# A change to a kernel

A Trainium2 kernel in Tile. Each change is traced through the code before it is run; then its result is given, and at the end why.

## The inputs

From the reference program:

~~~python
D_MODEL = 2048
BATCH = 1
SEQ = 256
DEPTH = 2
N_A_LAYERS = DEPTH // 2
N_B_LAYERS = DEPTH - N_A_LAYERS
RMS_EPS = 1e-6
ROPE_BASE = 10000.0
RET_HEADS = 8
RET_QK_DIM = D_MODEL // RET_HEADS
RET_V_DIM = 2 * D_MODEL // RET_HEADS
RET_CHUNK = 128
MLA_HEADS = D_MODEL // 128
MLA_NOPE_DIM = 128
MLA_ROPE_DIM = 64
MLA_V_DIM = 128
MLA_KV_RANK = 512
MLA_Q_RANK = 3 * MLA_KV_RANK
ATTN_BLOCK = 128
D_FF = 4 * D_MODEL
kernel_name = "yoco_retention_mla_hybrid"
_drawn_inputs = setup_inputs
def setup_inputs(seed: int = 0) -> dict:
    key = jax.random.key(seed)
    ks = jax.random.split(key, 24)
    f32 = jnp.float32
    out_gain = (2.0 * DEPTH) ** -0.5
    def w(k, shape, fan_in, gain=1.0):
        return jax.random.normal(k, shape, f32) * (gain * fan_in ** -0.5)
    def g(k, shape):
        return 1.0 + 0.02 * jax.random.normal(k, shape, f32)
    nA, nB = N_A_LAYERS, N_B_LAYERS
    ret_in_width = 2 * RET_HEADS * RET_QK_DIM + 2 * RET_HEADS * RET_V_DIM
    x = jax.random.normal(ks[0], (BATCH, SEQ, D_MODEL), f32)
    offset = jax.random.randint(ks[1], (BATCH, 1), 0, 1024, dtype=jnp.int32)
    positions = offset + jnp.arange(SEQ, dtype=jnp.int32)[None, :]
    return {
        "x": x,
        "positions": positions,
        "norm_mix": g(ks[2], (DEPTH, D_MODEL)),
        "norm_mlp": g(ks[3], (DEPTH, D_MODEL)),
        "ret_w_in": w(ks[4], (nA, D_MODEL, ret_in_width), D_MODEL),
        "ret_w_out": w(ks[5], (nA, RET_HEADS * RET_V_DIM, D_MODEL), RET_HEADS * RET_V_DIM, out_gain),
        "kv_norm_in": g(ks[6], (D_MODEL,)),
        "mla_w_kv_down": w(ks[7], (D_MODEL, MLA_KV_RANK + MLA_ROPE_DIM), D_MODEL),
        "mla_kv_norm": g(ks[8], (MLA_KV_RANK,)),
        "mla_w_kv_up": w(ks[9], (MLA_KV_RANK, MLA_HEADS * (MLA_NOPE_DIM + MLA_V_DIM)), MLA_KV_RANK),
        "mla_k_nope_norm": g(ks[10], (MLA_NOPE_DIM,)),
        "mla_k_pe_norm": g(ks[11], (MLA_ROPE_DIM,)),
        "mla_w_dq": w(ks[12], (nB, D_MODEL, MLA_Q_RANK), D_MODEL),
        "mla_q_norm": g(ks[13], (nB, MLA_Q_RANK)),
        "mla_w_uq": w(ks[14], (nB, MLA_Q_RANK, MLA_HEADS * (MLA_NOPE_DIM + MLA_ROPE_DIM)), MLA_Q_RANK),
        "mla_q_nope_norm": g(ks[15], (nB, MLA_NOPE_DIM)),
        "mla_q_pe_norm": g(ks[16], (nB, MLA_ROPE_DIM)),
        "mla_w_o": w(ks[17], (nB, MLA_HEADS * MLA_V_DIM, D_MODEL), MLA_HEADS * MLA_V_DIM, out_gain),
        "mlp_w1": w(ks[18], (DEPTH, D_MODEL, D_FF), D_MODEL),
        "mlp_w2": w(ks[19], (DEPTH, D_FF, D_MODEL), D_FF, out_gain),
    }
def setup_inputs(seed=0):
    import zlib
    import numpy as np
    out = dict(_drawn_inputs(seed))
    spreads = {}
    factors = {'norm_mix': 4.4,
     'norm_mlp': 3.551,
     'kv_norm_in': 8.0,
     'mla_kv_norm': 8.0,
     'mla_k_nope_norm': 8.0,
     'mla_k_pe_norm': 8.0,
     'mla_q_norm': 8.0,
     'mla_q_nope_norm': 8.0,
     'mla_q_pe_norm': 8.0}
    for name, (base, spread) in spreads.items():
        noise = np.random.default_rng([zlib.crc32(name.encode()), seed]).standard_normal(out[name].shape)
        drawn = base * np.exp(spread * noise) if base else spread * noise
        out[name] = jnp.asarray(drawn.astype(out[name].dtype))
    for name, factor in factors.items():
        out[name] = (out[name] * factor).astype(out[name].dtype)
    return out
~~~

## The kernel

This version passes the check below. Parts that the changes do not touch are left out, as marked.

~~~python
import itertools
import math
from contextlib import ExitStack
import numpy as np
import concourse.bass as bass
import concourse.tile as tile
from concourse import mybir
from concourse._compat import with_exitstack
F32 = mybir.dt.float32
F32R = mybir.dt.float32r
BF16 = mybir.dt.bfloat16
I32 = mybir.dt.int32
AF = mybir.ActivationFunctionType
ALU = mybir.AluOpType
AX = mybir.AxisListType
PSUM = bass.MemoryType.PSUM
P = 128
NT = 2
class Pairs:
    def __init__(self, tiles, sums, kinds):
        self.tiles, self.sums, self.kinds = tiles, sums, kinds
    def __len__(self):
        n = 0
        while n < len(self.tiles) and (n not in self.kinds or self.sums[n] is not None):
            n += 1
        return n
    def __getitem__(self, i):
        return self.tiles[i], self.sums[i]
S = NT * P
D = 2048
KD = D // P
NB = 4
EPS = 1e-6
RH, RDK, RDV = 8, 256, 512
NOPE, ROPE, MV, KVR, QR = 128, 64, 128, 512, 1536
KV_NBS, Q_NB = (320, 256), 384
GROUPS = (4, 4, 4, 4)
THREE, FOUR, HEAD, QUERY = (3, 5, 7), (1, 3, 5, 7), (2, 4, 5, 7), (4, 5, 7)
PI = math.pi
G_MIX0, G_MLP0, G_KV, G_MIX1, G_MLP1 = 0, 16, 32, 48, 64
G_CKV, G_CQ, G_KN, G_QN, G_ALL = 80, 84, 96, 97, 98
C_INVR, C_INVM, C_MASK, C_ID, C_ALL = 0, 128, 160, 544, 672
MAGIC = 1.5 * 2.0**23
MAGIC_HI = 1.5 * 2.0**35
def _pi_parts():
    two_pi = 2 * PI
    c1 = round(two_pi * 2**9) / 2**9
    c2 = round((two_pi - c1) * 2**23) / 2**23
    return c1, c2, two_pi - c1 - c2
@with_exitstack
def yoco(ctx: ExitStack, tc: tile.TileContext, a):
    nc = tc.nc
    pool = ctx.enter_context(tc.tile_pool(name="sb", bufs=1))
    psum = ctx.enter_context(tc.tile_pool(name="ps", bufs=1, space=PSUM))
    def f2k(shape, name, dtype=F32):
        return pool.tile([P, *shape], dtype, tag="f2k", bufs=14, name=name)
    def small(w, name):
        return pool.tile([P, w], F32, tag="small", bufs=36, name=name)
    def shaped(t, shape):
        v = t[:, : math.prod(shape)]
        return v.rearrange("p (a b) -> p a b", a=shape[0]) if len(shape) == 2 else v
    def bank(tag, shape, name):
        t = psum.tile([P, 512], F32, tag=tag, bufs=4 if tag == "acc" else 2, name=name)
        return shaped(t, shape)
    def two_banks(name):
        return psum.tile([P, 2, 512], F32, tag="at", bufs=1, name=name)
    def act_tile(name, dtype=F32R):
        return pool.tile([P, 2, 2, S], dtype, tag="act", bufs=24, name=name)
    queue = []
    clock, count = [0], itertools.count()
    def later(n, fn, rank=0):
        queue.append((clock[0] + n, rank, next(count), fn))
    def run_first():
        i = min(range(len(queue)), key=lambda i: queue[i][:3])
        queue.pop(i)[3]()
    def tick():
        clock[0] += 1
        while queue and min(q[0] for q in queue) <= clock[0]:
            run_first()
    def need(items, n):
        while len(items) < n:
            run_first()
    gains = pool.tile([P, G_ALL], F32, name="gains")
    cst = pool.tile([P, C_ALL], F32, name="cst")
    pos_i = pool.tile([P, NT], I32, name="pos_i")
    gpe = pool.tile([P, 2 * ROPE], F32, name="gpe")
# ... lines 87 to 89 left out
    neg_half = pool.tile([P, 16], F32, name="neg_half")
# ... lines 91 to 98 left out
    dram = ctx.enter_context(tc.tile_pool(name="dr", bufs=1, space=bass.MemoryType.DRAM))
    x_home = [[dram.tile([P, 512], F32, name=f"xh_{t}_{b}") for b in range(NB)] for t in range(NT)]
    x = [[None] * NB for t in range(NT)]
    def x_tiles(name, first=0):
        def bring(b):
            both = act_tile(f"x_{name}{b}", F32)
            for t in range(NT):
                x[t][b] = both[:, t].rearrange("p i s -> p (i s)")
                nc.gpsimd.dma_start(x[t][b], x_home[t][b])
        for b in range(first, NB):
            later(2 * b, lambda b=b: bring(b))
    def to_home(c, p):
        for j in range(2):
            for t in range(NT):
                for part in c[t][j]:
                    nc.gpsimd.dma_start(x_home[t][2 * p + j], part, accum_op=ALU.add)
    def into_x(done, c, p):
        for j in range(2):
            later(2 * j, lambda j=j: done(2 * p + j, [c[t][j] for t in range(NT)]))
    def gain(col):
        return gains[:, col : col + 1]
    def rstd(total, n, w, name):
        m = small(w, f"{name}_m")
        nc.gpsimd.tensor_scalar(m, total, 1.0 / n, EPS, op0=ALU.mult, op1=ALU.add)
        r = small(w, f"{name}_r")
        nc.gpsimd.tensor_tensor(r, m, neg_half[:, :w], op=ALU.pow)
        return r
    def rstds(total, sizes, name):
        w = total.free_size()
        m, r = small(w, f"{name}_m"), small(w, f"{name}_r")
        view = m.rearrange("p (t i h) -> p t i h", t=NT, i=len(sizes))
        for i, n in enumerate(sizes):
            nc.vector.tensor_scalar(view[:, :, i], total[:, :, i], 1.0 / n, EPS, op0=ALU.mult, op1=ALU.add)
        nc.gpsimd.tensor_tensor(r, m, neg_half[:, :w], op=ALU.pow)
        return r.rearrange("p (t i h) -> p t i h", t=NT, i=len(sizes))
    def square_sum(src, acc, name):
        junk = pool.tile([P, 512], BF16, tag="junk", bufs=1, name=f"{name}_sq")
        nc.scalar.activation(junk[:, : src.free_size()], src, AF.Square, accum_out=acc)
    def split(h, l, src, scale=None):
        if scale is None:
            nc.scalar.copy(h, src)
            nc.vector.tensor_tensor(l, src, h.bitcast(F32), op=ALU.subtract)
        else:
            nc.scalar.activation(h, src, AF.Copy, scale=scale)
            nc.vector.scalar_tensor_tensor(
                l, src, scale, h.bitcast(F32), op0=ALU.mult, op1=ALU.subtract
            )
    def split_act(v, src, scales=(None, None)):
        if scales == (None, None):
            split(v[:, :, 0], v[:, :, 1], src)
        else:
            for j in range(2):
                split(v[:, j, 0], v[:, j, 1], src[:, j], scales[j])
    def transposed(srcs, name):
        tp = bank("tp", [2, S], name)
        for j in range(2):
            for t in range(NT):
                nc.tensor.transpose(tp[:, j, t * P : (t + 1) * P], srcs(t, j), ident)
        return tp
    def stream(w, chunk, cols, name, use, done=None, load=None):
        raw = pool.tile([P, 2048], F32, tag="raw", bufs=4, name=f"{name}_raw")
# ... lines 160 to 164 left out
        for half in range(2):
            wh = pool.tile([P, 1024], F32R, tag="wh", bufs=5, name=f"{name}_wh{half}")
            wl = pool.tile([P, 1024], F32R, tag="wl", bufs=5, name=f"{name}_wl{half}")
# ... lines 168 to 176 left out
    def rows_256(acc, v, wh, wl, nb, first, last):
        for j in range(2):
            rh, rl = (w[:, j * nb : (j + 1) * nb] for w in (wh, wl))
            for t in range(NT):
                ah, al = (v[:, j, i, t * P : (t + 1) * P] for i in range(2))
                nc.tensor.matmul(acc[t], ah, rh, start=first and j == 0, stop=False)
                nc.tensor.matmul(acc[t], ah, rl, start=False, stop=False)
                nc.tensor.matmul(acc[t], al, rh, start=False, stop=last and j == 1)
    def piece(w, chunk, acc, act, g, nk, nb, name, done=None):
        need(act, 2 * g + 2)
        def use(half, wh, wl):
            k2 = 2 * g + half
            rows_256(acc, act[k2], wh, wl, nb, k2 == 0, k2 == nk // 2 - 1)
        stream(w, chunk, 4 * nb, f"{name}{g}", use, done and (lambda: done(acc)))
    def gemm_t(w, chunk0, act, nk, name, done):
        acc = accs(512, name)
        n = nk // 8
        for g in range(n):
            need(act, 4 * g + 4)
            def use(half, wh, wl):
                for j in range(4):
                    k = g * 8 + half * 4 + j
                    a = act[k // 2][:, k % 2]
                    for f in range(2):
                        cols = slice(j * 256 + f * P, j * 256 + (f + 1) * P)
                        def low():
                            nc.tensor.matmul(acc[f][:, 0:S], wl[:, cols], a[:, 0], start=False, stop=False)
                        if k > 0:
                            low()
                        nc.tensor.matmul(
                            acc[f], wh[:, cols], a.rearrange("p i s -> p (i s)"), start=k == 0, stop=k == nk - 1
                        )
                        if k == 0:
                            low()
            stream(w, chunk0 + g, 2048, f"{name}{g}", use, (lambda: done(acc)) if g == n - 1 else None)
    def quad(w, chunk, x, mm, name, by_column=False):
        raw = pool.tile([P, 2048], F32, tag="raw", bufs=4, name=f"{name}_raw")
        nc.sync.dma_start(raw, w[chunk])
        v, more = x
        def a(t, k):
            return [v[:, k, i, t * P : (t + 1) * P] for i in range(2)]
        def s(n):
            return [more[:, n // 2, i, n % 2 * P : (n % 2 + 1) * P] for i in range(2)]
        b = raw.rearrange("p (i n) -> p i n", i=4)
        def parts(src, part):
            n = src.free_size() // 512
            wh, wl = (
                pool.tile([P, 2, 512], F32R, tag=f"w{i}", bufs=5, name=f"{name}_w{i}{part}")[:, :n] for i in "hl"
            )
            split(wh, wl, src)
            return [[i[:, j] for i in (wh, wl)] for j in range(n)]
        if by_column:
            def column(j):
                upper, lower = parts(b[:, 1:3] if j else b[:, 0:4:3], j)
                for t in range(NT):
                    key = f"c{t + 1}{j + 1}"
                    mm(key, a(t, 0), upper)
                    mm(key, a(t, 1), lower)
# ... lines 235 to 262 left out
        mm("c21", a(1, 1), u4)
    def gemm_pair(w, chunk0, act, kinds, name, done, early=None, first_by_column=False):
        made = {}
        total, count = {}, {}
        for seven in kinds:
            for key in ("c11", "c12", "c21"):
                total[key] = total.get(key, 0) + (1 if seven else 2)
            for key in ("p1", "p5", "p6", "p7") if seven else ("c22", "c22"):
                total[key] = total.get(key, 0) + 1
        def get(key):
            if key not in made:
                if key in ("p6", "p7"):
                    both = two_banks(f"{name}_p67")
                    made["p6"], made["p7"] = both[:, 0], both[:, 1]
                else:
                    made[key] = bank("tp" if key[0] == "p" else "acc", [512], f"{name}_{key}")
            return made[key]
        def mm(key, lhs, rhs):
            dst, n = get(key), count.get(key, 0)
            count[key] = n + 1
            (ah, al), (bh, bl) = lhs, rhs
            nc.tensor.matmul(dst, ah, bh, start=n == 0, stop=False)
            nc.tensor.matmul(dst, ah, bl, start=False, stop=False)
            nc.tensor.matmul(dst, al, bh, start=False, stop=n == total[key] - 1)
        rests = []
        for i in range(len(kinds)):
            need(act, i + 1)
            v, more = act[i]
            last = i == len(kinds) - 1
            by_column = first_by_column and i < 2 or early is not None and last
            rest = quad(w, chunk0 + i, (v, more if kinds[i] else None), mm, f"{name}{i}", by_column)
            if by_column:
                rests.append(rest)
                if i == 0:
                    continue
                if not last:
                    tick()
                for rest in rests:
                    rest()
                rests = []
            if early and i + 1 < len(kinds) and kinds[i] and not any(kinds[i + 1 :]):
                queue.append((clock[0] + 1, -3, 0, lambda: early(made)))
            if i == len(kinds) - 1:
                queue.append((clock[0] + 1, -3, 0, lambda: done(made) if early else pair_out(made, name, done)))
            tick()
    def pair_out(c, name, done):
        o = {}
        for key in ("c22", "c12", "c11", "c21", "p1", "p5"):
            o[key] = f2k([512], f"{name}_{key}")
            nc.scalar.copy(o[key], c[key])
        v, u = (f2k([512], f"{name}_{i}") for i in "vu")
        nc.vector.tensor_tensor(v, c["p6"], o["p1"], op=ALU.add)
        nc.vector.tensor_tensor(u, c["p7"], v, op=ALU.add)
        def rest():
            nc.vector.tensor_tensor(v, o["p5"], v, op=ALU.subtract)
            nc.vector.tensor_tensor(o["p5"], o["p5"], u, op=ALU.subtract)
            done([[(o["c11"], o["p1"]), (o["c12"], v)], [(o["c21"], u), (o["c22"], o["p5"])]])
        later(1, rest)
    def summed(c):
        for row in c:
            for block in row:
                nc.vector.tensor_tensor(block[0], block[0], block[1], op=ALU.add)
        return [[block[0] for block in row] for row in c]
    def with_sums(blocks, name):
        blocks = blocks.rearrange("p j (t n) -> p (j t) n", t=NT)
        sums = f2k([4, P], f"{name}_sum")
        nc.vector.tensor_tensor(sums[:, 0:2], blocks[:, 0:2], blocks[:, 1:4:2], op=ALU.subtract)
        nc.vector.tensor_tensor(sums[:, 2], sums[:, 1], blocks[:, 0], op=ALU.subtract)
        nc.vector.tensor_tensor(sums[:, 3], blocks[:, 2], sums[:, 2], op=ALU.add)
        more = act_tile(f"{name}_more")
        split_act(more, sums.rearrange("p (j t) n -> p j (t n)", j=2))
        return more
    def accs(nb, name):
        return [bank("acc", [nb], f"{name}_acc{t}") for t in range(NT)]
    def gemm(w, chunk0, act, nk, nb, name, done):
        acc = accs(nb, name)
        n = nk // 4
        for g in range(n - 1):
            piece(w, chunk0 + g, acc, act, g, nk, nb, name)
        last_piece(w, chunk0, acc, act, nk, nb, name, done)
    def last_piece(w, chunk0, acc, act, nk, nb, name, done):
        g = nk // 4 - 1
        piece(w, chunk0 + g, acc, act, g, nk, nb, name, done)
    def x_block_t(blocks, b, g0s, outs, name, kinds, wait):
        for k2 in range(2):
            tp = transposed(
                lambda t, j: blocks[t][:, (2 * k2 + j) * P : (2 * k2 + j + 1) * P], f"{name}_tp{b}{k2}"
            )
            for g0, out, sums in zip(g0s, outs, kinds):
                scales = [gain(g0 + b * 4 + k2 * 2 + j) for j in range(2)]
                v = act_tile(f"{name}{g0}_{b}{k2}")
                if not sums:
                    split_act(v, tp, scales)
                    out.append(v)
                elif 2 * b + k2 in sums:
                    u = f2k([2, S], f"{name}u_{b}{k2}")
                    for j in range(2):
                        nc.scalar.activation(u[:, j], tp[:, j], AF.Copy, scale=scales[j])
                    split_act(v, u)
                    if wait is None:
                        out.append((v, with_sums(u, f"{name}{g0}_{b}{k2}")))
                        continue
                    out.append([v, None])
                    def sum_up(u=u, pair=out[-1], name=f"{name}{g0}_{b}{k2}"):
                        pair[1] = with_sums(u, name)
                    later(wait + k2, sum_up)
                else:
                    split_act(v, tp, scales)
                    out.append((v, None))
    def x_rstd(ss, name):
        r = []
        for t in range(NT):
            tot = small(1, f"{name}_tot{t}")
            nc.vector.reduce_sum(tot, ss[t], axis=AX.X)
            r.append(rstd(tot, D, 1, f"{name}{t}"))
        return r
    def add_to_x(acc, b, ss, name):
        for t in range(NT):
            for part in acc[t] if isinstance(acc[t], tuple) else (acc[t],):
                nc.vector.tensor_tensor(x[t][b], part, x[t][b], op=ALU.add)
            if ss is not None:
                square_sum(x[t][b], ss[t][:, b : b + 1], f"{name}_{t}{b}")
    def into_next(ss, g0s, outs, r, name, kinds, wait=None):
        def done(b, acc):
            add_to_x(acc, b, ss, name)
            blocks = [x[t][b] for t in range(NT)]
            for t in range(NT):
                nc.gpsimd.dma_start(x_home[t][b], blocks[t])
            later(1, lambda: x_block_t(blocks, b, g0s, outs, name, kinds, wait))
            if b == NB - 1:
                r.extend(x_rstd(ss, name))
        return done
    c1, c2, c3 = _pi_parts()
    pos_f = pool.tile([P, NT], F32, name="pos_f")
    def sincos(inv, w, name, pos_f=pos_f):
        n = NT * w
        def f2k(shape, name):
            return shaped(act_tile(name, F32).rearrange("p j i s -> p (j i s)"), shape)
        ang = f2k([NT, w], f"{name}_ang")
        for t in range(NT):
            nc.gpsimd.tensor_scalar(ang[:, t], inv, pos_f[:, t : t + 1], None, op0=ALU.mult)
        flat = ang.rearrange("p t w -> p (t w)")
        k = f2k([2, n], f"{name}_k")
        for i in range(2):
            nc.gpsimd.tensor_scalar(k[:, i], flat, 1 / (2 * PI), 0.25 * i, op0=ALU.mult, op1=ALU.add)
        nc.gpsimd.tensor_scalar(k, k, MAGIC, -MAGIC, op0=ALU.add, op1=ALU.add)
        kh = f2k([2, n], f"{name}_kh")
        nc.gpsimd.tensor_scalar(kh, k, MAGIC_HI, -MAGIC_HI, op0=ALU.add, op1=ALU.add)
        kl = f2k([2, n], f"{name}_kl")
        nc.gpsimd.tensor_tensor(kl, k, kh, op=ALU.subtract)
        r = f2k([2, n], f"{name}_rr")
        both = flat.unsqueeze(1).to_broadcast([P, 2, n])
        part = f2k([2, n], f"{name}_part")
        def less(dst, src, kk, c):
            nc.gpsimd.tensor_scalar(part, kk, c, None, op0=ALU.mult)
            nc.gpsimd.tensor_tensor(dst, src, part, op=ALU.subtract)
        less(r, both, kh, c1)
        for kk, c in ((kl, c1), (kh, c2), (kl, c2), (k, c3)):
            less(r, r, kk, c)
        nc.gpsimd.tensor_scalar(r[:, 1], r[:, 1], PI / 2, None, op0=ALU.add)
        nc.gpsimd.tensor_scalar(k, r, 1 / (2 * PI), MAGIC, op0=ALU.mult, op1=ALU.add)
        nc.gpsimd.tensor_scalar(k, k, -MAGIC, None, op0=ALU.add)
        for c in (c1, c2 + c3):
            less(r, r, k, c)
        lim = 3.1415925
        nc.gpsimd.tensor_scalar(r, r, lim, -lim, op0=ALU.min, op1=ALU.max)
        def finish(zero, late=None):
            sc = f2k([2, n], f"{name}_sc")
            if late is not None:
                nc.scalar.copy(sc[:, 0, 0:1], late)
            nc.scalar.activation(sc, r, AF.Sin, bias=zero)
            return sc.rearrange("p i (t w) -> p i t w", t=NT)
        return finish
    scale = (NOPE + ROPE) ** -0.5
    rope_tab = pool.tile([P, 2, S], F32, name="rope_tab")
    pe_tabs = [[pool.tile([P, 2, ROPE], F32, name=f"petab{t}{i}") for i in range(2)] for t in range(NT)]
    gqn = pool.tile([P, 1], F32, name="gqn")
    def mla_tables():
        sm = mla_sc[0](no_turn[0])
        for t in range(NT):
            for i, s in ((0, 1.0), (1, scale)):
                tab = pe_tabs[t][i]
                g = gpe[:, i * ROPE : (i + 1) * ROPE]
                for half in range(2):
                    cols = slice(half * 32, half * 32 + 32)
                    other = slice(32 - half * 32, 64 - half * 32)
                    nc.vector.scalar_tensor_tensor(
                        tab[:, 0, cols], sm[:, 1, t], s, g[:, cols], op0=ALU.mult, op1=ALU.mult
                    )
                    nc.vector.scalar_tensor_tensor(
                        tab[:, 1, cols], sm[:, 0, t], s * (2 * half - 1), g[:, other], op0=ALU.mult, op1=ALU.mult
                    )
    def ret_tables():
        nc.gpsimd.tensor_copy(pos_f, pos_i)
        ret_sc.append(sincos(cst[:, C_INVR : C_INVR + 128], 128, "tr"))
    def scale_tables():
        r0.extend(x_rstd(ss0, "n0"))
        zero = small(1, "no_turn")
        nc.gpsimd.tensor_scalar(zero, r0[1], 0.0, None, op0=ALU.mult)
        no_turn.append(zero)
        sc = ret_sc[0](zero, first_u[0][:, 0, 0:1])
        scaled = f2k([2, NT, P], "tr_scaled")
        for t in range(NT):
            nc.vector.tensor_scalar(scaled[:, :, t], sc[:, :, t], r0[t], None, op0=ALU.mult)
        def turn():
            nc.scalar.copy(rope_tab, transposed(lambda t, j: scaled[:, j, t], "tr_tp"))
        later(2, turn)
    act0, sums0, r0, ret_sc, mla_sc, no_turn, first_u = [], [], [], [], [], [], []
    def first_inputs(c, weights=None):
        t = f2k([2, S], f"x0t_{c}")
        if c:
            nc.sync.dma_start(t, a["xt"][:, 2 * c : 2 * c + 2, :])
        else:
            for j in range(2):
                nc.sync.dma_start(t[:, j], a["xt"][:, j, :])
                weights(512 * j, 512 * (j + 1))
        v = act_tile(f"a0_{c}")
        split_act(v, t, [gain(G_MIX0 + 2 * c + j) for j in range(2)])
        act0.append(v)
        sums0.append(None)
        if c in HEAD:
            def again():
                t = f2k([2, S], f"x0s_{c}")
                nc.sync.dma_start(t, a["xt"][:, 2 * c : 2 * c + 2, :])
                def sum_up():
                    for j in range(2):
                        nc.scalar.activation(t[:, j], t[:, j], AF.Copy, scale=gain(G_MIX0 + 2 * c + j))
                    sums0[c] = with_sums(t, f"a0s_{c}")
                later(2, sum_up)
            later({2: 22, 4: 10, 5: 10, 7: 12}[c], again)
    ss0 = [small(NB, f"ss0_{t}") for t in range(NT)]
    def x_in(t, b):
        return a["x"][t * P : (t + 1) * P, b * 512 : (b + 1) * 512]
    def load_x(b):
        for t in range(NT):
            x0 = f2k([512], f"x0_{t}{b}")
            nc.sync.dma_start(x0, x_in(t, b))
            square_sum(x0, ss0[t][:, b : b + 1], f"n0_{t}{b}")
    def load_home(b):
        for t in range(NT):
            x0 = f2k([512], f"xh_{t}{b}")
            nc.sync.dma_start(x0, x_in(t, b))
            later(1, lambda t=t, x0=x0: nc.gpsimd.dma_start(x_home[t][b], x0))
    def start(c, raw):
        def weights(lo, hi):
            nc.sync.dma_start(raw[:, lo:hi], a["ret_w_gv0"][c][:, lo:hi])
        if c == 0:
            first_inputs(c, weights)
            weights(1024, 1536)
            weights(1536, 2048)
        else:
            weights(0, 1024)
            first_inputs(c)
            weights(1024, 2048)
        if c == 1:
            nc.sync.dma_start(pos_i, a["pos"])
            nc.sync.dma_start(cst[:, :C_MASK], a["cst"][:, :C_MASK])
        if c == 2:
            ret_tables()
        if c == 3:
            nc.sync.dma_start(cst[:, C_MASK:], a["cst"][:, C_MASK:])
            nc.sync.dma_start(gpe, a["gpe"])
            for b in range(NB):
                later(1 + b, lambda b=b: load_x(b))
                later(23 + 2 * b, lambda b=b: load_home(b))
            later(7, scale_tables)
    def ret_rope(acc, out, name, wait):
        u = f2k([2, S], f"{name}_u")
        first_u.append(u)
        for i in range(2):
            nc.scalar.copy(u[:, i], acc[i][:, S:])
            nc.vector.tensor_tensor(u[:, i], acc[i][:, 0:S], u[:, i], op=ALU.add)
        def rotate():
            q = f2k([2, S], f"{name}_q")
            v = f2k([2, S], f"{name}_v")
            cos = rope_tab[:, 1].unsqueeze(1).to_broadcast([P, 2, S])
            nc.vector.tensor_tensor(q, u, cos, op=ALU.mult)
            for i in range(2):
                nc.vector.tensor_tensor(v[:, i], u[:, 1 - i], rope_tab[:, 0], op=ALU.mult)
            nc.vector.tensor_tensor(q[:, 0], q[:, 0], v[:, 0], op=ALU.subtract)
            nc.vector.tensor_tensor(q[:, 1], q[:, 1], v[:, 1], op=ALU.add)
            out.append(q)
        later(wait, rotate)
    def ret_scores(h, qk, out):
        dec = f2k([S], f"dec{h}")
        nc.sync.dma_start(dec, a["decay"][h])
        def go():
            q, k = qk
            sc = bank("tp", [3 * P], f"sc{h}")
            for m in range(NT):
                dst = sc[:, m * S : m * S + S - m * P]
                for j in range(2):
                    nc.tensor.matmul(dst, k[:, j, m * P : (m + 1) * P], q[:, j, m * P : S], start=j == 0, stop=j == 1)
            st = f2k([3 * P], f"st{h}")
            nc.vector.tensor_tensor(st[:, 0:S], sc[:, 0:S], dec, op=ALU.mult)
            nc.vector.tensor_tensor(st[:, S:], sc[:, S:], dec[:, 0:P], op=ALU.mult)
            sh = f2k([3 * P], f"sh{h}", F32R)
            sl = f2k([3 * P], f"sl{h}", F32R)
            split(sh, sl, st)
            out.extend((sh, sl))
        return go
    def ret_out(h, s, v, gate, y_act):
        o = two_banks(f"o{h}")
        ys = []
        for t in range(NT):
            for m in range(t + 1):
                lo = m * S + (t - m) * P
                sh, sl = (i[:, lo : lo + P] for i in s)
                vh, vl = v[m]
                nc.tensor.matmul(o[:, t], sh, vh, start=m == 0, stop=False)
                nc.tensor.matmul(o[:, t], sh, vl, start=False, stop=False)
                nc.tensor.matmul(o[:, t], sl, vh, start=False, stop=m == t)
        for t in range(NT):
            so = small(1, f"so{h}{t}")
            square_sum(o[:, t], so, f"o{h}{t}")
            ro = rstd(so, RDV, 1, f"o{h}{t}")
            y = f2k([512], f"y{h}{t}")
            nc.vector.scalar_tensor_tensor(y, o[:, t], ro, gate[t], op0=ALU.mult, op1=ALU.mult)
            ys.append(y)
        if h == 0:
            no_move, pos = small(1, "no_move"), small(NT, "pos_m")
            nc.gpsimd.tensor_scalar(no_move, ro, 0.0, None, op0=ALU.mult)
            nc.gpsimd.tensor_scalar(pos, pos_f, no_move, None, op0=ALU.add)
            mla_sc.append(sincos(cst[:, C_INVM : C_INVM + 32], 32, "tm", pos))
            later(23, mla_tables)
        def turn():
            for k2 in range(2):
                tp = transposed(lambda t, j: ys[t][:, (2 * k2 + j) * P : (2 * k2 + j + 1) * P], f"ytp{h}{k2}")
                yt = act_tile(f"y{h}{k2}")
                more = None
                if len(y_act) in (HEAD if h < RH // 2 else THREE[1:]):
                    u = f2k([2, S], f"yu{h}{k2}")
                    nc.scalar.copy(u, tp)
                    split_act(yt, u)
                    more = with_sums(u, f"y{h}{k2}")
                else:
                    split_act(yt, tp)
                y_act.append((yt, more))
        later(2, turn)
    ss = [small(NB, f"ss1_{t}") for t in range(NT)]
    act, r = [], []
    into_n1 = into_next(ss, [G_MLP0], [act], r, "n1", [FOUR])
    halves = [[], []]
    def ret_projected(h, qk, gate, v, s):
        def keyed(acc):
            ret_rope(acc, qk, f"rk{h}", 0 if h else 1)
            later(3 if h == 1 else 2, ret_scores(h, qk, s))
        gemm_t(a["ret_w_qk"], h * 2, act0, KD, f"rq{h}", lambda acc: ret_rope(acc, qk, f"rq{h}", 0 if h else 3))
        gemm_t(a["ret_w_qk"], (RH + h) * 2, act0, KD, f"rk{h}", keyed)
    def ret_valued(src, h, s, v, gate, wait=1):
        for t in range(NT):
            vh = f2k([512], f"vh{h}{t}", F32R)
            vl = f2k([512], f"vl{h}{t}", F32R)
            split(vh, vl, src[t], r0[t])
            v.append((vh, vl))
        later(wait, lambda: ret_out(h, s, v, gate, halves[h // 4]))
    def ret_out_half(i):
        w = a["ret_w_out"]
        if i:
            x_tiles("ro")
        for p in range(2):
            kinds = THREE[1:] if i else HEAD
            def done(c, p=p):
                into_x(into_n1, c, p) if i else to_home(c, p)
            gemm_pair(w, p * 16 + 8 * i, halves[i], [k in kinds for k in range(8)], f"ro{i}{p}", done)
    for h in range(RH):
        qk, gate, v, s = [], [], [], []
        if h == 0:
            both = [accs(512, name) for name in ("rg0", "rv0")]
            def raws(v=v, s=s, gate=gate):
                src = [[f2k([512], f"{name}_raw{t}") for t in range(NT)] for name in ("gate", "v")]
                for i in range(2):
                    for t in range(NT):
                        nc.scalar.copy(src[i][t], both[i][t])
                def silu():
                    for t in range(NT):
                        g = f2k([512], f"gate0{t}")
                        nc.scalar.activation(g, src[0][t], AF.Silu, scale=r0[t])
                        gate.append(g)
                later(5, silu)
                later(4, lambda: ret_valued(src[1], 0, s, v, gate, 3))
            for c in range(KD // 2):
                def use(half, wh, wl, c=c):
                    rows_256(both[half], act0[c], wh, wl, 512, c == 0, c == KD // 2 - 1)
                stream(
                    a["ret_w_gv0"], c, 2048, f"gv{c}", use, raws if c == KD // 2 - 1 else None,
                    lambda raw, c=c: start(c, raw),
                )
            ret_projected(h, qk, gate, v, s)
            continue
        def paired(c, h=h, gate=gate, v=v, s=s):
            c = summed(c)
            for t in range(NT):
                nc.scalar.activation(c[t][0], c[t][0], AF.Silu, scale=r0[t])
                gate.append(c[t][0])
            ret_valued([c[t][1] for t in range(NT)], h, s, v, gate)
        ret_projected(h, qk, gate, v, s)
        if h == RH // 2:
            ret_out_half(0)
        need(r0, NT)
        kinds = HEAD if h > 1 else HEAD[1:]
        gemm_pair(
            a["ret_w_gv"], (h - 1) * 8, Pairs(act0, sums0, kinds), [k in kinds for k in range(8)], f"rp{h}", paired
        )
    ret_out_half(1)
    def mlp(layer, act, r, done):
        w1, w2 = a[f"mlp_w1_{layer}"], a[f"mlp_w2_{layer}"]
        f0 = 0
        for gi, nf in enumerate(GROUPS):
            hid, blocks = [], []
            last = gi == len(GROUPS) - 1
            def up(c, p, hid=hid, blocks=blocks, last=last):
                need(r, NT)
                c = summed(c)
                for t in range(NT):
                    for i in range(2):
                        nc.scalar.activation(c[t][i], c[t][i], AF.Relu, scale=r[t])
                def turn(i):
                    for q in (2 * i, 2 * i + 1):
                        name = f"hid{layer}_{p}{q}"
                        tp = transposed(
                            lambda t, j: c[t][q // 2][:, (q % 2 * 2 + j) * P : (q % 2 * 2 + j + 1) * P], f"{name}_tp"
                        )
                        u = f2k([2, S], f"{name}_u")
                        nc.scalar.activation(u, tp, AF.Square)
                        v = act_tile(name)
                        split_act(v, u)
                        blocks.append((v, with_sums(u, name) if len(blocks) in (THREE if last and not layer else FOUR) else None))
                        hid.append(v)
                later(0, lambda: turn(0))
                later(1, lambda: turn(1))
            for p in range(f0 // 2, (f0 + nf) // 2):
                kinds = THREE[not p :] if p % 2 or not p else FOUR
                gemm_pair(
                    w1, p * 8, act, [i in kinds for i in range(8)], f"u{layer}_{p}", lambda c, p=p, up=up: up(c, p)
                )
            if last:
                x_tiles(f"mlp{layer}", 2 * layer)
            for p in range(2):
                if last and layer:
                    if p:
                        gemm_pair(
                            w2, p * 32 + 2 * f0, blocks, [i in FOUR[:3] for i in range(2 * nf)], "last", done, sums_out
                        )
                    else:
                        gemm_pair(
                            w2, 2 * f0, blocks, [i in THREE for i in range(2 * nf)], f"d{layer}_{gi}{p}", first_out
                        )
                    continue
                def add(c, p=p, last=last):
                    into_x(done, c, p) if last else to_home(c, p)
                kinds = [i in (FOUR if p and not last else THREE) for i in range(2 * nf)]
                gemm_pair(w2, p * 32 + 2 * f0, blocks, kinds, f"d{layer}_{gi}{p}", add)
            f0 += nf
    def out_of(t, b):
        return a["out"][t * P : (t + 1) * P, b * 512 : (b + 1) * 512]
    def first_out(c):
        to_home(c, 0)
        for b in range(2):
            for t in range(NT):
                nc.gpsimd.dma_start(out_of(t, b), x_home[t][b])
    def sums_out(c):
        o = {}
        for key in ("p1", "p5"):
            o[key] = f2k([512], f"last_{key}")
            nc.scalar.copy(o[key], c[key])
        v, u = (f2k([512], f"last_{i}") for i in "vu")
        nc.vector.tensor_tensor(v, c["p6"], o["p1"], op=ALU.add)
        nc.vector.tensor_tensor(u, c["p7"], v, op=ALU.add)
        def rest():
            nc.vector.tensor_tensor(x[0][2], x[0][2], o["p1"], op=ALU.add)
            nc.vector.tensor_tensor(v, o["p5"], v, op=ALU.subtract)
            nc.vector.tensor_tensor(x[1][2], x[1][2], u, op=ALU.add)
            nc.vector.tensor_tensor(u, o["p5"], u, op=ALU.subtract)
            nc.vector.tensor_tensor(x[0][3], x[0][3], v, op=ALU.add)
            nc.vector.tensor_tensor(x[1][3], x[1][3], u, op=ALU.add)
        later(1, rest)
    ss = [small(NB, f"ss2_{t}") for t in range(NT)]
    act_kv, act_q, r2 = [], [], []
    mlp(0, act, r, into_next(ss, [G_KV, G_MIX1], [act_kv, act_q], r2, "n2", [(), QUERY], 8))
    def pe_rope(dst, u, src, t, i, heads):
        def tab(j, lo, n):
            return pe_tabs[t][i][:, j, lo : lo + n].unsqueeze(1).to_broadcast([P, heads, n])
        nc.vector.tensor_tensor(dst, src, tab(0, 0, 64), op=ALU.mult)
        nc.vector.tensor_tensor(u[:, :, 0:32], src[:, :, 32:64], tab(1, 0, 32), op=ALU.mult)
        nc.vector.tensor_tensor(u[:, :, 32:64], src[:, :, 0:32], tab(1, 32, 32), op=ALU.mult)
        nc.vector.tensor_tensor(dst, dst, u, op=ALU.add)
    down = [[], []]
    sck = [small(2, f"sck{t}") for t in range(NT)]
    rc, ckv = [], []
    kpe_t = pool.tile([P, 2, S], F32R, name="kpe_t")
    def downed(acc, b):
        need(r2, NT)
        for t in range(NT):
            d = f2k([KV_NBS[b]], f"down{t}{b}")
            nc.scalar.activation(d, acc[t], AF.Copy, scale=r2[t])
            down[t].append(d)
            square_sum(d[:, 0:S], sck[t][:, b : b + 1], f"ck{t}{b}")
        if b == 0:
            return
        kps = []
        tot = small(2 * NT, "cktot").rearrange("p (t i h) -> p t i h", t=NT, i=2)
        for t in range(NT):
            nc.vector.reduce_sum(tot[:, t, 0], sck[t], axis=AX.X)
            square_sum(down[t][0][:, S:], tot[:, t, 1], f"kpe{t}")
        r = rstds(tot, [KVR, ROPE], "ck")
        for t in range(NT):
            rc.append(r[:, t, 0])
            raw, rp = down[t][0][:, S:], r[:, t, 1]
            kp = f2k([2, 2, ROPE], f"kp{t}")
            nc.vector.tensor_scalar(kp[:, 1, 1], raw, rp, None, op0=ALU.mult)
            pe_rope(kp[:, 0, 0:1], kp[:, 1, 0:1], kp[:, 1, 1:2], t, 0, 1)
            parts = f2k([2, 2, ROPE], f"kpp{t}", F32R)
            for i in range(2):
                nc.scalar.copy(parts[:, 0, i], kp[:, 0, 0])
            nc.vector.tensor_tensor(parts[:, 1, 0], kp[:, 0, 0], parts[:, 0, 0].bitcast(F32), op=ALU.subtract)
            nc.vector.memset(parts[:, 1, 1].bitcast(F32), 0.0)
            kps.append(parts.bitcast(F32))
        def turn():
            tp = transposed(lambda t, j: kps[t][:, j].rearrange("p h c -> p (h c)"), "kpe_tp")
            nc.scalar.copy(kpe_t, tp)
        def turn_latent(k2):
            tp = transposed(lambda t, j: down[t][k2][:, j * P : (j + 1) * P], f"ckvtp{k2}")
            v = act_tile(f"ckv{k2}")
            split_act(v, tp, [gain(G_CKV + 2 * k2 + j) for j in range(2)])
            ckv.append(v)
        later(1, lambda: turn_latent(0))
        later(1, lambda: turn_latent(1))
        later(2, turn)
    first = [accs(n, f"kd{b}") for b, n in enumerate(KV_NBS)]
    for rows in (range(2), range(2, 4)):
        for b, n in enumerate(KV_NBS):
            for g in rows:
                piece(
                    a[f"mla_w_kv_down_{b}"], g, first[b], act_kv, g, KD, n, f"kd{b}",
                    done=(lambda acc, b=b: downed(acc, b)) if g == 3 else None,
                )
    ssq = [small(3, f"ssq{t}") for t in range(NT)]
    cq, rq = [], []
    def queried(src, b, wait, dst=None):
        cqb = []
        for t in range(NT):
            c = dst[t] if dst else f2k([512], f"cq{b}{t}")
            nc.scalar.activation(c, src[t], AF.Copy, scale=r2[t])
            square_sum(c, ssq[t][:, b : b + 1], f"cq{b}{t}")
            cqb.append(c)
            if b == 2:
                tot = small(1, f"cqtot{t}")
                nc.vector.reduce_sum(tot, ssq[t], axis=AX.X)
                rq.append(rstd(tot, QR, 1, f"cq{t}"))
        def turn():
            for k2 in range(2):
                tp = transposed(lambda t, j: cqb[t][:, (2 * k2 + j) * P : (2 * k2 + j + 1) * P], f"cqtp{b}{k2}")
                v = act_tile(f"cq{b}{k2}")
                split_act(v, tp, [gain(G_CQ + b * 4 + 2 * k2 + j) for j in range(2)])
                cq.append(v)
        later(wait, turn)
    def queried_pair(c):
        c = summed(c)
        for j in range(2):
            block = [c[t][j] for t in range(NT)]
            queried(block, j, 1 + j, block)
    gemm_pair(a["mla_w_dq"], 0, act_q, [k in QUERY for k in range(8)], "dq0", queried_pair)
    gemm(a["mla_w_dq2"], 0, [v for v, _ in act_q], KD, 512, "dq2", lambda acc: queried(acc, 2, 1))
    k_t, v_s, vs = [], [], []
    def keyed(acc, b):
        if b % 2 == 0:
            vs.append(act_tile(f"v{b}", F32))
        vt = vs[-1][:, b % 2].rearrange("p t (h c) -> p t h c", h=2)
        v_s.append(vt)
        kr = []
        s2 = small(2 * NT, f"skn{b}").rearrange("p (t i h) -> p t i h", t=NT, i=1)
        for t in range(NT):
            src = acc[t].rearrange("p (h c) -> p h c", h=2)
            k = f2k([2, 2, NOPE], f"kn{b}{t}")
            nc.scalar.activation(k[:, 0], src[:, :, 0:NOPE], AF.Copy, scale=rc[t])
            nc.scalar.activation(vt[:, t], src[:, :, NOPE:], AF.Copy, scale=rc[t])
            nc.vector.tensor_tensor(k[:, 1], k[:, 0], k[:, 0], op=ALU.mult)
            nc.vector.reduce_sum(s2[:, t, 0], k[:, 1], axis=AX.X)
            kr.append(k)
        rn = rstds(s2, [NOPE], f"kn{b}")
        for t in range(NT):
            k = kr[t]
            nc.vector.tensor_tensor(
                k[:, 1], k[:, 0], rn[:, t, 0].unsqueeze(2).to_broadcast([P, 2, NOPE]), op=ALU.mult
            )
        def turn():
            tp = transposed(lambda t, j: kr[t][:, 1, j], f"kntp{b}")
            kt = act_tile(f"kt{b}")
            split(kt[:, 0], kt[:, 1], tp, gain(G_KN))
            k_t.append(kt)
        later(2, turn)
    def keys(b):
        gemm(a["mla_w_kv_up"], b, ckv, 4, 512, f"ku{b}", lambda acc: keyed(acc, b))
    for b in range(7):
        keys(b)
    nc.vector.tensor_scalar(gqn, gain(G_QN), scale, None, op0=ALU.mult)
    o_act = []
    waits = [(3, 3, 3, 2)] * 4 + [(3, 3, 3, 3), (3, 3, 3, 2)] + [(3, 3, 2, 2), (2, 2, 2, 1)]
    def query(acc, b):
        qr, qu = [], []
        sq = small(4 * NT, f"sq{b}").rearrange("p (t i h) -> p t i h", t=NT, i=2)
        for t in range(NT):
# ... lines 866 to 891 left out
        def turn():
            tp = transposed(lambda t, j: qr[t][0][:, j, 0:NOPE], f"qntp{b}")
            raw = f2k([2, S], f"qt{b}")
            nc.scalar.activation(raw, tp, AF.Copy, scale=gqn)
            qt = [f2k([2, S], f"qt{b}{i}", F32R) for i in range(2)]
            split(qt[0], qt[1], raw)
            tp = transposed(lambda t, j: qr[t][1][:, j].rearrange("p i c -> p (i c)"), f"qptp{b}")
            qpe = f2k([2, S], f"qpe{b}", F32R)
            nc.scalar.copy(qpe, tp)
            later(waits[b][1], lambda: score(b, qt, qpe), -1)
# ... lines 902 to 937 left out
        def turn():
            pt = []
            for hh in range(2):
                tp = bank("tp", [3 * P], f"ptp{b}{hh}")
                for i, src in enumerate((p[0][:, hh], p[1][:, hh, 0:P], p[1][:, hh, P:])):
                    nc.tensor.transpose(tp[:, i * P : (i + 1) * P], src, ident)
                o = f2k([3 * P], f"pt{b}{hh}")
                nc.scalar.copy(o, tp)
                pt.append(o)
            later(waits[b][3], lambda: values(b, pt))
        later(waits[b][2], turn, -2)
    def values(b, pt):
# ... lines 950 to 953 left out
        v = act_tile(f"ot{b}")
        if b in THREE[1:]:
            u = f2k([2, S], f"ou{b}")
            nc.scalar.copy(u, o)
# ... lines 958 to 968 left out
    into_n3 = into_next(ss, [G_MLP1], [act], r, "n3", [FOUR])
    for p, kinds in enumerate((THREE[2:], THREE[1:])):
        gemm_pair(
            a["mla_w_o"], p * 8, o_act, [k in kinds for k in range(8)], f"wo{p}",
            lambda c, p=p: into_x(into_n3, c, p), first_by_column=not p,
        )
    def finish(c):
        for i, (key, t, b) in enumerate((("c12", 0, 3), ("c22", 1, 3), ("c11", 0, 2), ("c21", 1, 2))):
            nc.vector.tensor_tensor(x[t][b], c[key], x[t][b], op=ALU.add)
            (nc.scalar if i % 2 else nc.sync).dma_start(out_of(t, b), x[t][b])
# ... lines 979 to 981 left out
def _chunks(w, nb, kb=4):
    k, n = w.shape
    w = w.reshape(k // (kb * P), kb, P, n // nb, nb).transpose(3, 0, 2, 1, 4)
    return np.ascontiguousarray(w).reshape(-1, P, kb * nb)
def _quads(w):
    k, n = w.shape
    w = w.reshape(k // 256, 2, P, n // 1024, 2, 512).transpose(3, 0, 2, 1, 4, 5)
    w = np.stack([w[:, :, :, 0, 0], w[:, :, :, 0, 1], w[:, :, :, 1, 1], w[:, :, :, 1, 0]], axis=3)
    return np.ascontiguousarray(w).reshape(-1, P, 2048)
def _constants():
# ... lines 992 to 1002 left out
    cst[:, C_ID : C_ID + P] = np.eye(P)
    lg = np.log1p(-np.exp2(-5.0 - np.arange(RH, dtype=np.float64)))
    diff = np.arange(S)[None, :] - i[:, None]
    dec = np.where(diff >= 0, np.exp(np.maximum(diff, 0) * lg[:, None, None]), 0.0) * RDK**-0.5
    return cst, dec.astype(f)
def kernel(**inputs):
# ... lines 1009 to 1012 left out
    def cols(v):
        return v.reshape(-1, P).T
# ... lines 1015 to 1023 left out
    gv = np.stack(
        [w_in[:, -RH * RDV :].reshape(D, RH, RDV), w_in[:, 2 * RH * RDK : -RH * RDV].reshape(D, RH, RDV)], axis=2
    )
    arrays = {
# ... lines 1028 to 1033 left out
        "decay": dec,
        "ret_w_qk": _chunks(w_in[:, : 2 * RH * RDK], RDK, 8),
        "ret_w_gv0": gv[:, 0].reshape(KD // 2, 2, P, 2, RDV).transpose(0, 2, 3, 1, 4).reshape(KD // 2, P, 4 * RDV),
        "ret_w_gv": _quads(gv[:, 1:].reshape(D, (RH - 1) * 2 * RDV)),
        "ret_w_out": _quads(g["ret_w_out"][0]),
        "mla_w_kv_up": _chunks(g["mla_w_kv_up"], 512),
# ... lines 1040 to 1052 left out
    aps = {
        n: nc.dram_tensor(f"in_{n}", v.shape, mybir.dt.from_np(v.dtype), kind="ExternalInput").ap()
        for n, v in arrays.items()
    }
    aps["out"] = nc.dram_tensor("out_0", (S, D), F32, kind="ExternalOutput").ap()
# ... lines 1058 to 1062 left out
~~~

## The check

Each version is built for the chip and then run in the instruction-level simulator with its race detector on. The run must end, and the outputs must be finite and agree with the reference within bounds. A version can fail by a data race, a semaphore race, a deadlock, NaN or inf, wrong values, a read of memory that it has not written, or a refusal by the build. The simulator fills memory that was never written with NaN and refuses most reads of bytes that still belong to an earlier tile. Tile gives a tile its slot at its first write; tiles of one tag take their slots in the order in which the code first writes them, while other ready work may be reordered; a deadlock over slots is found when the kernel is built. The race detector takes semaphore waits and drains, with what follows from them, as order. Queue order serves between TensorE's matmuls and transposes, except in the row-tile case below; on another engine it does not order a compute instruction's write after an earlier compute instruction's read, whatever the distance. It also counts as data races, when nothing orders them, two engines on one PSUM bank and 32-partition quadrant, reads included; two matmuls from different row tiles of one tiling mode into one bank and quadrant; and two Pool instructions in which different Q7 cores both read or both write the same 16 partitions, the cores being counted from each operand's start partition. A wait on an engine's compute instruction covers its earlier compute instructions. Most reads of SBUF or PSUM bytes last written under another tensor's name are refused, padding included.

## Change 1, to the kernel above

~~~diff
--- before.py
+++ after.py
@@ -590,7 +590,7 @@
                 tp = transposed(lambda t, j: ys[t][:, (2 * k2 + j) * P : (2 * k2 + j + 1) * P], f"ytp{h}{k2}")
                 yt = act_tile(f"y{h}{k2}")
                 more = None
-                if len(y_act) in (HEAD if h < RH // 2 else THREE[1:]):
+                if len(y_act) in (HEAD if h < RH // 2 else THREE):
                     u = f2k([2, S], f"yu{h}{k2}")
                     nc.scalar.copy(u, tp)
                     split_act(yt, u)
@@ -621,7 +621,7 @@
         if i:
             x_tiles("ro")
         for p in range(2):
-            kinds = THREE[1:] if i else HEAD
+            kinds = THREE[p:] if i else HEAD
             def done(c, p=p):
                 into_x(into_n1, c, p) if i else to_home(c, p)
             gemm_pair(w, p * 16 + 8 * i, halves[i], [k in kinds for k in range(8)], f"ro{i}{p}", done)
~~~

### Trace

1. The diff.
 - Hunk 1, `turn` in `ret_out`: for h >= 4 the set goes from `THREE[1:]` = (5, 7) to `THREE` = (3, 5, 7). Entry 3 of `halves[1]` (h = 5, k2 = 1) gains `yu51` and a sums tile (tag f2k) and a `more` tile (tag act).
 - Hunk 2, `ret_out_half(1)`: `kinds` becomes `THREE[p:]`, so p = 0 takes (3, 5, 7) and p = 1 stays at (5, 7). This touches p1/p5 (PSUM tag "tp", 2 slots) and p6/p7 (tag "at", 1 slot).

2. Does every seven-product chunk have its sums? `len(y_act)` runs 0,1 for h=4, 2,3 for h=5, 4,5 for h=6 and 6,7 for h=7. Entry 3 is made with `more = with_sums(u, ...)`, and p = 0 passes `more if kinds[i] else None`. p = 1 passes None at chunk 3. The bytes are written under their own names; closed.

3. Are the accumulation counts still right? p = 0 has 3 sevens and 5 others. `total` gives c11/c12/c21: 3 + 10 = 13, c22: 5 * 2 = 10, and p1, p5, p6, p7: 3 each. They are computed from the same `kinds` list that selects the products, so `start` and `stop` follow it, as far as the printed part of `quad` shows.

4. Do the act slots (24) suffice? At the end of rp7, act0 has 8 tiles, sums0 has 4, and entries 0-5 with mores 3 and 5 hold 8: 20. Later, `halves[1]` takes at most 11, the x tiles 4 and the first n1 blocks 6: 21. No block there.

5. And f2k (14)? The h = 5 turn emits `yu51` after the transposes that read `ys`, then one sums tile. The h = 6 turn already makes the same pair at k2 = 1 (index 5), at the same distance into the next head's projections. The added demand matches one already placed in an equal phase.

6. Moving the first seven from chunk 5 to chunk 3 changes when p1, p5, p6 and p7 are first written. `get` takes `bank("tp" if key[0] == "p" else "acc", ...)`, and "tp" has `bufs=... else 2`. So p1 and p5 hold both tp slots from chunk 3 until `pair_out` copies them, after chunk 7. Question: does a transpose that chunks 6 and 7 need fall inside that window?

7. Tick count by hand, with T the tick after chunk 7 of rp7:
 - T: `pair_out` of rp7 runs (queued at `clock[0] + 1`) and queues `later(1, rest)`, due T+1.
 - `ret_out_half(1)`, p = 0: `need(act, 1)` holds, since entries 0-5 exist. Chunk 0, tick T+1: `rest` calls `paired`, `ret_valued` queues `ret_out` with `wait=1`, due T+2.
 - Chunk 1, tick T+2: `ret_out(7)` writes "at" with o7, reads it, and ends in `later(2, turn)`, due T+4.
 - Chunk 2, tick T+3: the turn is not yet due.
 - Chunk 3: `need(act, 4)` holds, so nothing is pulled from the queue. It is now a seven, so its matmuls make the first writes of p1, p5 and the p6/p7 pair.
 - Tick T+4: `turn` for h = 7 calls `transposed`, whose `bank("tp", ...)` tile ytp70 is first written after p1 and p5.

 The ticks used are those printed in `gemm_pair`; part of `quad` is left out, and nothing printed there ticks.

8. Can ytp70 get a slot? Tiles of one tag are first written in code order, so ytp70 stands behind p1 and p5. Their release needs `nc.scalar.copy(o[key], c[key])` in `pair_out`, which needs the p1 and p5 sums complete: chunk 7 still adds to each (`total` 3). Chunk 7 reads entry 7 of `halves[1]`, and `y_act.append((yt, more))` fills that from ytp71, written after ytp70. The chain is a circle: ytp70 waits for p1, p1 waits for chunk 7, chunk 7 waits for ytp71.

9. Does reordering break it? The matmuls of chunk 7 depend on data from the blocked transpose, so no ready work frees a tp slot. Before the diff the first seven was chunk 5, and T+4 follows chunk 3, so both ytp7 tiles were written before p1. The tag "at" is not the blocker, since o7 at T+2 precedes p6/p7.

10. Weighing: sums, counts, act and f2k close; the two tp slots form a cycle by the order of first writes alone, on every schedule. The forecast is a slot deadlock found when the kernel is built, ahead of any numerical result.

Verdict before the run: it deadlocks (chance of passing: 4 in 100).

### Result

The version deadlocked.

~~~text
DeadlockException: Deadlock detected!
Tile ytp70_5982 (needed by I-5983, InstMatmult from kernel.py::156) is waiting for a slot of tag 'tp' of pool 'ps' (bufs=2); all of that tag's slots are held by ro10_p1_5940, ro10_p5_5961.
Tile ro113_raw_6334 (needed by I-6335, InstDMACopy from kernel.py::214) is waiting for a slot of tag 'raw' of pool 'sb' (bufs=4); all of that tag's slots are held by ro107_raw_6120, ro110_raw_6178, ro111_raw_6228, ro112_raw_6290.
Tile ro107_wh3_6152 (needed by I-6154, InstTensorCopy from kernel.py::139) is waiting for a slot of tag 'wh' of pool 'sb' (bufs=5); all of that tag's slots are held by ro106_wh0_6088, ro106_wh1_6104, ro107_wh0_6122, ro107_wh1_6132, ro107_wh2_6142.
If the tiles on a line above must be live at the same time, raise bufs= for their tag or give some of them another tag.
  line 1058, in kernel: with tile.TileContext(nc) as tc:
~~~

## Trying a fix

Steps 7 and 8 found this: ytp70 is refused a slot of tag tp because ro10_p1 and ro10_p5 hold both, and the raw and wh lines follow from it. The repair must place both ytp7 tiles before chunk 3, so head 7's turn must run at T+3.

~~~diff
--- before.py
+++ after.py
@@ -599,5 +599,5 @@
                     split_act(yt, tp)
                 y_act.append((yt, more))
-        later(2, turn)
+        later(1 if h == RH - 1 else 2, turn)
     ss = [small(NB, f"ss1_{t}") for t in range(NT)]
     act, r = [], []
~~~

The turn now runs at the tick after chunk 2, so ytp70 and ytp71 precede p1 and p5, and chunk 7 finds entry 7 filled. During p = 1 the n1 block transposes keep their ticks before the first seven at chunk 5. The f2k and act tiles of the turn come one tick earlier, with rp7's chunks already finished, so space should hold. The remaining risks are a hidden slot cycle and the rounding of one more seven-product chunk. Chance of passing: 88 in 100.

The patched version passed the check.

The pass confirms that turning head 7 one tick earlier breaks the slot cycle with the added seven kept; the patched version was not run on a chip. "must run at T+3" is too strong: T+2 also precedes chunk 3. The patch cures the fault. It gives up one chunk of other work between head 7's `ret_out` and its transposes. A `wait` of 0 in `ret_valued` for head 7 also gives T+3.

## Why change 1 failed

The rule is that tiles of one tag take their slots at first write, in code order. It comes from the stated behaviour of the builder, and the message bears it out. Before the change the first seven of this pair was chunk 5, two chunks later, and that distance alone kept head 7's turn ahead of p1 and p5.

On a chip. The build stops while the instructions are being ordered, so no program exists and nothing reaches a chip.

The trace in hindsight. Steps 7 and 8 decided it: the tick count puts the turn after chunk 3, and the message confirms it.

Steps 4 and 5 (act, f2k) were estimates. The deadlock message lists neither tag, and the pass of the patched version shows that both suffice with the turn one tick earlier. Step 7 leaned on the left-out part of `quad` not ticking.

To carry over. When a change moves the first seven-product chunk of a pair earlier, or a pending tile of the same PSUM tag later, count the ticks of every such tile: each one that a chunk of that pair needs, up to its last seven-product chunk, must be first written before p1 and p5 hold both slots.
